# A change to a kernel

A Trainium2 kernel in Tile for eight cores. Each change is traced through the code before it is run; then its result is given, and at the end why.

## The inputs

From the reference program:

~~~python
D_MODEL = 1024
BATCH = 1
SEQ = 256
DEPTH = 2
GRID_W = 64
CTX_LEN = 256
ROPE_THETA = 10000.0
NORM_EPS = 1e-6
LB_FLOOR = 1e-30
Q_BLOCK = 128
CHUNK = 64
DA_HEADS = 4
DA_QK_DIM = 64
DA_V_DIM = 2 * DA_QK_DIM
HG_HEADS = 4
HG_K_DIM = 64
HG_V_DIM = 64
GD_HEADS = 4
GD_K_DIM = 64
GD_V_DIM = 64
GD_CONV = 3
FFN_CONV = 3
D_FF = 2816
DA_QK_W = DA_HEADS * 2 * DA_QK_DIM
DA_V_W = DA_HEADS * DA_V_DIM
HG_K_W = HG_HEADS * HG_K_DIM
HG_V_W = HG_HEADS * HG_V_DIM
GD_K_W = GD_HEADS * GD_K_DIM
GD_V_W = GD_HEADS * GD_V_DIM
MIX_W = DA_V_W + HG_V_W + GD_V_W
IN_SPLIT = (DA_QK_W, DA_QK_W, DA_V_W, HG_K_W, HG_V_W, 2 * HG_K_W, HG_V_W,
            2 * GD_K_W + GD_V_W, 2 * GD_HEADS, 2 * GD_HEADS, GD_V_W)
IN_COLS = sum(IN_SPLIT)
F32 = jnp.float32
kernel_name = "hybrid_diffattn_hgrn2_gdn_convffn_dit"
_drawn_inputs = setup_float32
def setup_float32(seed: int = 0) -> dict:
    key = jax.random.key(0)
    ks = jax.random.split(key, 24)
    def nrm(k, shape, s):
        return jax.random.normal(k, shape, F32) * s
    dt = jnp.exp(jax.random.uniform(ks[15], (DEPTH, 2, GD_HEADS), F32, math.log(1e-3), math.log(1e-1)))
    return {
        'x': nrm(ks[0], (BATCH, SEQ, D_MODEL), 1.0),
        'c': nrm(ks[1], (BATCH, D_MODEL), 1.0),
        'ctx': nrm(ks[2], (BATCH, CTX_LEN, D_MODEL), 1.0),
        'c_ctx': nrm(ks[3], (D_MODEL,), 1.0),
        'ada_w': nrm(ks[4], (DEPTH, D_MODEL, 6 * D_MODEL), 0.5 * D_MODEL ** -0.5),
        'ada_b': nrm(ks[5], (DEPTH, 6 * D_MODEL), 0.01),
        'norm_g': 1.0 + nrm(ks[6], (DEPTH, 4, D_MODEL), 0.02),
        'w_in': nrm(ks[7], (DEPTH, D_MODEL, IN_COLS), D_MODEL ** -0.5),
        'w_out': nrm(ks[8], (DEPTH, MIX_W, D_MODEL), MIX_W ** -0.5),
        'da_lambda': nrm(ks[9], (DEPTH, 4, DA_QK_DIM), 0.1),
        'da_subln_g': 1.0 + nrm(ks[10], (DEPTH, DA_V_DIM), 0.02),
        'hg_lb_logits': nrm(ks[11], (DEPTH, 2, HG_K_W), 0.1),
        'hg_norm_g': 1.0 + nrm(ks[12], (DEPTH, HG_V_DIM), 0.02),
        'gd_conv_w': nrm(ks[13], (DEPTH, GD_CONV, 2 * GD_K_W + GD_V_W), GD_CONV ** -0.5),
        'gd_a_log': jnp.log(jax.random.uniform(ks[14], (DEPTH, 2, GD_HEADS), F32, 1.0, 16.0)),
        'gd_dt_bias': dt + jnp.log(-jnp.expm1(-dt)),
        'gd_norm_g': 1.0 + nrm(ks[16], (DEPTH, GD_V_DIM), 0.02),
        'ffn_w_up': nrm(ks[17], (DEPTH, D_MODEL, 2 * D_FF), D_MODEL ** -0.5),
        'ffn_conv_w': nrm(ks[18], (DEPTH, FFN_CONV, 2 * D_FF), FFN_CONV ** -0.5),
        'ffn_conv_b': nrm(ks[19], (DEPTH, 2 * D_FF), 0.01),
        'ffn_w_down': nrm(ks[20], (DEPTH, D_FF, D_MODEL), D_FF ** -0.5),
    }
def setup_float32(seed=0):
    import zlib
    import numpy as np
    out = dict(_drawn_inputs(seed))
    spreads = {}
    factors = {'norm_g': 2.873,
     'da_lambda': 4.228,
     'da_subln_g': 8.0,
     'hg_lb_logits': 8.0,
     'hg_norm_g': 8.0,
     'gd_norm_g': 8.0,
     'ffn_conv_b': 8.0}
    for name, (base, spread) in spreads.items():
        noise = np.random.default_rng([zlib.crc32(name.encode()), seed]).standard_normal(out[name].shape)
        drawn = base * np.exp(spread * noise) if base else spread * noise
        out[name] = jnp.asarray(drawn.astype(out[name].dtype))
    for name, factor in factors.items():
        out[name] = (out[name] * factor).astype(out[name].dtype)
    return out
def setup_inputs():
    return {k: jnp.asarray(v).astype(jnp.bfloat16) for k, v in setup_float32(0).items()}
~~~

## The kernel

This version passes the check below. Parts that the changes do not touch are left out, as marked.

~~~python
# ... lines 1 to 4 stand in the diff
from concourse import mybir
BF = mybir.dt.bfloat16
F32 = mybir.dt.float32
U8 = mybir.dt.uint8
AF = mybir.ActivationFunctionType
OP = mybir.AluOpType
AX = mybir.AxisListType
G8 = [list(range(8))]
EPS = 1e-6
LEV = [1, 2, 4, 8, 16, 32, 64]
FT = [(0, 128), (128, 128), (256, 96)]
def input_shard_spec():
    ax = ("core_a", "core_b", "hbm")
    return {
        "ada_w": (None, None, ax),
        "ada_b": (None, ax),
        "ffn_w_down": (None, ax, None),
    }
def _tables():
# ... lines 24 to 28 left out
    PL = np.zeros((2, 128, 2, 256), np.float32)
# ... lines 30 to 44 left out
    rows, cols = tok // 64, tok % 64
# ... lines 46 to 62 left out
    t["mu"] = np.ascontiguousarray(mx.transpose(2, 1, 0))
    s = np.arange(128)
    t["incl"] = (s[:, None] <= s[None, :]).astype(np.float32).astype(bf)
    sel = np.zeros((128, 4, 64), np.float32)
    for R in range(8):
        for i in range(16):
            for c in range(4):
                sel[R * 16 + i, c, c * 16 + i] = 1
    t["sel"] = sel.astype(bf)
# ... lines 72 to 87 stand in the diff
    nc = tc.nc
    V, A, PE, PO, SP = nc.vector, nc.scalar, nc.tensor, nc.gpsimd, nc.sync
    pid = nc.partition_id()
    d = pid % 2
    h = pid // 2
    tabs = {k: nc.inline_tensor(v, name="tab_" + k) for k, v in _tables().items()}
    with (
        tc.sbuf_pool(name="cst", bufs=1) as cp,
        tc.sbuf_pool(name="wts", bufs=1) as wp,
        tc.sbuf_pool(name="act", bufs=1) as ap,
        tc.sbuf_pool(name="tmp", bufs=2) as tp,
        tc.psum_pool(name="psp", bufs=1) as pp,
        tc.manual_schedule(engines={mybir.EngineType.SP, mybir.EngineType.Pool}),
    ):
# ... lines 102 to 112 left out
        def ps(st=None):
            st = stream(st)
            return pp.tile([128, 512], F32, name=nm("ps"), tag="ps" + st, bufs=NB[st])
        def psb(st=None):
            st = stream(st)
            return pp.tile([128, 1024], BF, name=nm("psb"), tag="ps" + st, bufs=NB[st])
        def T(shape, dt=BF, name="t", pool=None, tag=None):
            return (pool or ap).tile(shape, dt, name=nm(name), tag=tag or name)
        def mm(out, lhsT, rhs, start=True, stop=True):
            return PE.matmul(out, lhsT, rhs, start=start, stop=stop)
        cond = cp.tile([16, 128], BF, name="cond")
        SP.dma_start(out=cond[0:8, :], in_=ins["c"][0].rearrange("(k p) -> k p", p=128))
        SP.dma_start(out=cond[8:16, :], in_=ins["c_ctx"][:].rearrange("(k p) -> k p", p=128))
        xo = ap.tile([64, 1024], BF, name="xo_in", tag="send")
        for src, r0 in ((ins["x"], 0), (ins["ctx"], 32)):
            for c in range(2):
                A.dma_start(
# ... lines 130 to 138 stand in the diff
            for hf in range(2):
                SP.dma_start(
                    out=w[:, hf * 4:hf * 4 + 4, :],
                    in_=ins["ada_w"][l].rearrange("(k p) n -> p k n", p=128)[:, hf * 4:hf * 4 + 4, :])
            adaw.append(w)
        load_ada(0)
        adab = cp.tile([12, 128], BF, name="adab")
        SP.dma_start(out=adab[:], in_=ins["ada_b"][:, :].rearrange("l (j p) -> (l j) p", p=128))
        ngr = cp.tile([64, 128], BF, name="ngr")
        SP.dma_start(out=ngr[:], in_=ins["norm_g"][:, :, :].rearrange("l m (k p) -> (l m k) p", p=128))
# ... lines 149 to 151 left out
        def load_in(l):
            wi = ins["w_in"][l].rearrange("(k p) n -> p k n", p=128)
            wa = wp.tile([128, 8, 128], BF, name=f"wa{l}", tag="wa")
            wr = wp.tile([128, 8, 128], BF, name=f"wr{l}", tag="wr")
            wg = wp.tile([128, 8, 192], BF, name=f"wg{l}", tag="wg")
            wb = wp.tile([128, 8, 322], BF, name=f"wb{l}", tag="wb")
            wab = wp.tile([128, 8, 16], BF, name=f"wab{l}", tag="wab")
# ... lines 159 to 167 stand in the diff
            wi = ins["w_in"][l].rearrange("(k p) n -> p k n", p=128)
            for j in range(2):
                SP.dma_start(out=W[l]["wa"][:, :, j * 64:j * 64 + 64], in_=wi[:, :, bass.ds(pid * 64 + 512 * j, 64)])
        def load_gate(l):
            wi = ins["w_in"][l].rearrange("(k p) n -> p k n", p=128)
            wgate = wp.tile([128, 8, 512], BF, name=f"wgate{l}", tag="wgate")
            SP.dma_start(out=wgate[:, :, 0:256], in_=wi[:, :, 2560:2816])
            SP.dma_start(out=wgate[:, :, 256:512], in_=wi[:, :, 3600:3856])
            W[l].update(wgate=wgate)
        def load_wo(l, dep=None):
# ... lines 178 to 180 left out
            for q in range(2):
                SP.dma_start(out=wo[:, q * 4:q * 4 + 4, :], in_=ins["w_out"][l].rearrange("(k p) n -> p k n", p=128)[:, q * 4:q * 4 + 4, :])
            W[l].update(wo=wo)
        def load_ffn(l, dep=None):
# ... lines 185 to 189 left out
            up = ins["ffn_w_up"][l].rearrange("(k p) n -> p k n", p=128)
            for j in range(2):
                SP.dma_start(out=wu[:, :, j * 352:j * 352 + 352], in_=up[:, :, bass.ds(pid * 352 + 2816 * j, 352)])
            for i, (o, n) in enumerate(FT):
                SP.dma_start(out=wd[0:n, i, :], in_=ins["ffn_w_down"][l, o:o + n, :])
# ... lines 195 to 209 stand in the diff
        lpb = cp.tile([128, 2, 256], BF, name="lpb")
        lbl = cp.tile([128, 2, 64], BF, name="lbl")
        gdab = cp.tile([128, 2, 2], BF, name="gdab")
        hgn = cp.tile([64, 2, 64], BF, name="hgn")
        gdn = cp.tile([64, 2, 64], BF, name="gdn")
        dan = cp.tile([64, 2, 128], BF, name="dan")
        D = SP.dma_start
        D(out=gcr[:], in_=ins["gd_conv_w"].rearrange("l j (q x) -> (l j) q x", q=3)[:, :, bass.ds(h * 64, 64)])
        load_in(0)
        def load_more(dep):
            gated(W[0]["wa"][0:1, 0, 0:1], dep)
            gated(tf[0:1, 0:1], dep)
            load_qk(0)
# ... lines 223 to 229 stand in the diff
            D(out=fcr[0:6], in_=ins["ffn_conv_w"].rearrange("l j (g x) -> (l j) g x", g=2)[:, :, bass.ds(pid * 352, 352)])
            D(out=fcr[6:8], in_=ins["ffn_conv_b"].rearrange("l (g x) -> l g x", g=2)[:, :, bass.ds(pid * 352, 352)])
# ... lines 232 to 238 stand in the diff
            load_ffn(0)
            load_in(1)
            load_qk(1)
# ... lines 242 to 249 stand in the diff
            p = ps()
# ... lines 251 to 260 stand in the diff
        PE.transpose(p0[:, 32:96], ngr[:], ident[0:64, 0:64])
        condT = cp.tile([128, 2, 8], BF, name="condT")
        V.tensor_copy(condT[:].rearrange("p w k -> p (w k)"), p0[:, 0:16])
        adabT = cp.tile([128, 12], F32, name="adabT")
        V.tensor_copy(adabT[:], p0[:, 16:28])
        ngT = cp.tile([128, 2, 4, 8], F32, name="ngT")
# ... lines 267 to 269 left out
        def conditioning(l):
            pt = ps()
            for j in range(6):
                for k in range(8):
                    mm(pt[:, j * 2:j * 2 + 2], adaw[l][:, k, j * 128:j * 128 + 128], condT[:, :, k], start=(k == 0), stop=(k == 7))
            mymod = cp.tile([128, 6, 2], F32, name=f"mymod{l}")
            V.tensor_tensor(mymod[:], pt[:, 0:12].rearrange("p (j w) -> p j w", w=2),
                            adabT[:, l * 6:l * 6 + 6].unsqueeze(2).to_broadcast([128, 6, 2]), OP.add)
            ev = cp.tile([128, 8, 12], F32, name=f"modT{l}")
# ... lines 279 to 283 left out
            for st in range(2):
                gs = cp.tile([128, 8, 2], F32, name=f"gs{l}{st}")
                V.tensor_scalar(gs[:], mod(l, 3 * st + 1), 1.0, None, OP.add)
                V.tensor_tensor(gs[:], gs[:], ngT[:, l, 2 * st, :].unsqueeze(2).to_broadcast([128, 8, 2]), OP.mult)
# ... lines 288 to 290 left out
        def gate_rows(l, st):
            g = T([128, 8, 2], F32, "gtmp", tp)
            V.tensor_tensor(g[:], mod(l, 3 * st + 2), ngT[:, l, 2 * st + 1, :].unsqueeze(2).to_broadcast([128, 8, 2]), OP.mult)
            gb = T([128, 8, 64], BF, "gbtmp", tp)
            V.tensor_copy(gb[:].rearrange("p k (w t) -> p k w t", w=2), g[:].unsqueeze(3).to_broadcast([128, 8, 2, 32]))
            pt = psb("D")
            for k in range(8):
                PE.transpose(pt[0:64, k * 128:k * 128 + 128], gb[:, k, :], ident[:])
            r = cp.tile([64, 1024], BF, name=f"gate{l}{st}")
            V.tensor_copy(r[:], pt[0:64, :])
# ... lines 301 to 313 stand in the diff
            for k in range(8):
                PE.transpose(pt[:, k * n:k * n + n], xn[0:n, k * 128:k * 128 + 128], ident[0:n, 0:n])
            return pt
        def mod_gather(l, st, n, name, pt):
            ho = T([128, 8, 64], BF, name + "o", tp)
            nw = n // 32
            tmp = T([128, 512], F32, "modtmp", tag="lab")
            gv = GS[l, st][:, :, 0:nw].unsqueeze(3).to_broadcast([128, 8, nw, 32])
            sv = mod(l, 3 * st)[:, :, 0:nw].unsqueeze(3).to_broadcast([128, 8, nw, 32])
            tv = tmp[:, 0:8 * n].rearrange("p (k w t) -> p k w t", k=8, w=nw)
            V.tensor_tensor(tv, pt[:, 0:8 * n].rearrange("p (k w t) -> p k w t", k=8, w=nw), gv, OP.mult)
            hov = ho[:].rearrange("p k t -> p (k t)")[:, 0:8 * n]
            V.tensor_tensor(hov.rearrange("p (k w t) -> p k w t", k=8, w=nw), tv, sv, OP.add)
# ... lines 327 to 340 left out
        def conv3(pv, w, n, ncol, out, bias=None):
            if bias is None:
                A.activation(out, pv, AF.Copy, scale=w(1))
            else:
                A.activation(out, pv, AF.Identity, scale=w(1), bias=bias)
            s = ncol // 256
            o3 = out.rearrange("p (s t) -> p s t", s=s)
# ... lines 348 to 366 stand in the diff
            p1 = psb("D")
            fcw = cp.tile([128, 3, 2, 8], F32, name="fcw")
            V.memset(fcw[:], 0.0)
            for i, (o, n) in enumerate(FT):
                for g in range(2):
                    PE.transpose(p1[0:n, (i * 2 + g) * 8:(i * 2 + g) * 8 + 8], fcr[:, g, o:o + n], ident[0:8, 0:8])
                V.tensor_copy(fcw[0:n, i].rearrange("p g r -> p (g r)"), p1[0:n, i * 16:i * 16 + 16])
            coef = []
            for l in range(2):
# ... lines 376 to 380 left out
                V.tensor_reduce(sm[:], pr[:], AX.X, OP.add)
                A.activation(sm[:], sm[:], AF.Exp)
                lam = T([128, 1], F32, "lam", tp)
                V.tensor_tensor(lam[:], sm[:, 0:1], sm[:, 1:2], OP.subtract)
# ... lines 385 to 397 left out
            lb1 = cp.tile([128, 64], F32, name="lb1")
            V.tensor_tensor(lb1[:], e01[:, 1, :], sme[:], OP.mult)
            lb1m = cp.tile([128, 64], F32, name="lb1m")
            V.tensor_scalar(lb1m[:], lb1[:], -1.0, 1.0, OP.mult, OP.add)
            lb1f = cp.tile([128, 64], F32, name="lb1f")
            V.tensor_scalar(lb1f[:], lb1[:], 1e-30, None, OP.max)
            return fcw, coef, lb1m, lb1f
        for l in range(2):
            w = W[l]
            lam_init = 0.8 - 0.6 * math.exp(-0.3 * l)
            hown, hTt = (hown0, hTt0) if l == 0 else mod_gather(l, 0, 64, "hT", norm_part(64))
            hP = hTt[:].rearrange("p w k r t -> p k w (r t)")
            hN = hTt[:].rearrange("p w k r (c i) -> p k w c r i", c=2)
            if l == 1:
                load_ffn(1, hTt[0:1, 0, 0, 0, 0:1])
            for j in range(4):
                PO.tensor_copy(w["wr"][:, :, j * 32:j * 32 + 32], w["wa"][:, :, (j ^ 1) * 32:(j ^ 1) * 32 + 32])
            PO.tensor_copy(w["wb"][:, :, 320:322].unsqueeze(3), w["wab"][:].rearrange("p k (a x) -> p k a x", a=2)[:, :, :, bass.ds(d * 4 + h, 1)])
# ... lines 416 to 453 stand in the diff
                mm(pR[:, 0:256], w["wr"][:, k, :], hP[:, k, 0], start=(k == 0), stop=(k == 7))
            qT = T([64, 512], BF, "qT")
            kT = T([64, 512], BF, "kT")
            t1 = T([128, 256], F32, "t1")
            t2 = T([128, 256], F32, "t2")
            V.tensor_tensor(t1[:], pA[:, 0:256], rope[:, 0, :], OP.mult)
            V.tensor_tensor(t2[:], pR[:, 0:256], rope[:, 1, :], OP.mult)
            qn_ = lambda b: qT[:, b * 256:b * 256 + 256].rearrange("p (c r i) -> p r c i", r=8, c=2)
            pv_ = lambda a: a.rearrange("p (r c i) -> p r c i", r=8, c=2)
            V.tensor_tensor(qn_(0), pv_(t1[0:64]), pv_(t2[0:64]), OP.add)
            V.tensor_tensor(kT[:, 0:256], t1[64:128], t2[64:128], OP.add)
            A.activation(qn_(1), pv_(pA[0:64, 256:512]), AF.Copy, scale=0.125)
            A.activation(kT[:, 256:512], pA[64:128, 256:512], AF.Copy)
            pg = ps("D")
            nown = 64 if l == 0 else 32
# ... lines 469 to 534 stand in the diff
                A.activation(egr[b * 64:b * 64 + 64, :], pgr[b * 64:b * 64 + 64, b * 256:b * 256 + 256], AF.Exp)
            gq, gk, gkb = (T([128, 256], BF, n) for n in ("gq", "gk", "gkb"))
            for i, dst in enumerate((gq, gk, gkb)):
                p = ps("A")
                for b in range(2):
                    for j in range(2):
                        mm(p[b * 64:b * 64 + 64, 0:256], xf[:, b * 2 + j, i * 64:i * 64 + 64], pm[:, j, :], start=(j == 0), stop=(j == 1))
                (A.copy if i == 1 else V.tensor_copy)(dst[:], p[:, 0:256])
            xt = T([128, 4, 256], BF, "xt")
            for b in range(2):
                p = ps("A")
                for c in range(2):
                    for j in range(2):
                        mm(p[:, c * 256:c * 256 + 256], pm[:, j, c * 128:c * 128 + 128], xf[:, b * 2 + j, 64:320], start=(j == 0), stop=(j == 1))
                (A.copy if b == 1 else V.tensor_copy)(xt[:, b * 2:b * 2 + 2, :].rearrange("p c e -> p (c e)"), p[:])
# ... lines 550 to 553 left out
                p = ps("A")
# ... lines 555 to 568 left out
                p = ps("A")
# ... lines 570 to 576 left out
                p = ps("A")
# ... lines 578 to 582 left out
                    py = ps("A")
# ... lines 584 to 589 left out
                    pz = ps("A")
# ... lines 591 to 612 left out
                p = ps("A")
# ... lines 614 to 618 left out
                p = ps("A")
# ... lines 620 to 624 left out
            p = ps("A")
# ... lines 626 to 629 left out
            p = ps("A")
# ... lines 631 to 634 left out
            p = ps("A")
# ... lines 636 to 644 left out
            p = ps("A")
# ... lines 646 to 649 left out
            V.tensor_tensor(qw[0:64], qg[0:64], p[0:64, 0:256], OP.subtract)
            if l == 0:
                V.tensor_tensor(qw[64:128, 128:256], qg[64:128, 128:256], p[64:128, 128:256], OP.subtract)
# ... lines 653 to 655 left out
            for b in blks:
                p = ps("A")
                for c in (2 * b, 2 * b + 1):
                    o_ = p[:, (c % 2) * 64:(c % 2) * 64 + 64]
                    mm(o_, SCT[:, c, :], uw[:, c, 0:64], start=True, stop=(c == 2))
# ... lines 661 to 690 stand in the diff
                v = lambda t: t.rearrange("p (n u x) -> p n u x", u=2, x=B)
                bv, ev = v(hb[:]), v(E[:, li, :])
                ref = bv[:, :, 0, B - 1:B]
                nb = 128 // B
                V.tensor_tensor(ev[:, :, 0, :], ref.to_broadcast([128, nb, B]), bv[:, :, 0, :], OP.subtract)
                V.tensor_tensor(ev[:, :, 1, :], bv[:, :, 1, :], ref.to_broadcast([128, nb, B]), OP.subtract)
            hb2 = r3(hb[:])
            V.tensor_tensor(r3(E[:, 7, :]), hb2[:, :, 127:128].to_broadcast([128, 2, 128]), hb2, OP.subtract)
            PO.tensor_copy(E[:, 8, :], hb[:])
            Eb = T([128, 9, 256], BF, "Eb")
            A.activation(Eb[:], E[:], AF.Exp)
            el = T([128, 2], F32, "el")
            A.activation(el[:], hb2[:, :, 127], AF.Exp)
            QE = T([128, 8, 256], BF, "QE")
            KE = T([128, 8, 256], BF, "KE")
            bl = lambda a, n: a[:].unsqueeze(1).to_broadcast([128, n, 256])
            V.tensor_tensor(KE[:], Eb[:, 0:8, :], bl(hk, 8), OP.mult)
# ... lines 708 to 747 left out
            for b in blks:
                p = ps("H")
                for c in (2 * b, 2 * b + 1):
                    o_ = p[:, (c % 2) * 64:(c % 2) * 64 + 64]
# ... lines 752 to 761 left out
            for qt in range(nch):
                lo = 0 if qt < 2 else 256
                nk = 512 - lo
                pS = ps("D")
# ... lines 766 to 771 left out
                ptp = psb("D")
# ... lines 773 to 776 left out
                pO = ps("D")
                for c in range(nk // 128):
                    mm(pO[:, 0:128], PT[:, c * 128:c * 128 + 128], vda[:, lo // 128 + c, :], start=(c == 0), stop=(c == nk // 128 - 1))
                V.reciprocal(sm[:], sm[:])
                V.tensor_tensor(sm[:], sm[:], coef[l][:], OP.mult)
                A.activation(send[:, qt, 0:128], pO[:, 0:128], AF.Copy, scale=sm[:])
            rx = T([64, 8, 256], BF, "rx", tag="Eb")
            with tc.collective(replica_groups=G8, shared_outs=[rx[:]], sems=1) as cc:
                (recv,) = cc.sems
                inc = cc.remote_dma_broadcast_einops(rx[0:nown], send[:, 0:nch, :], remote_sem=recv, rearrange="R (S i) c f -> S (c i) R f")
                cc.wait_inc(recv, inc, acquire=[rx[:]])
            sd = T([64, 4, 256], F32, "sd", tag="QE")
            rv = rx[0:nown].rearrange("p (h d) f -> p h d f", d=2)
            V.tensor_tensor(sd[0:nown], rv[:, :, 0, :], rv[:, :, 1, :], OP.add)
            sqo = T([64, 4, 256], F32, "sqo", tag="KE")
            A.activation(sqo[0:nown], sd[0:nown], AF.Square)
# ... lines 793 to 803 stand in the diff
            V.scalar_tensor_tensor(mixn[0:nown, 0:512].rearrange("p (h e) -> p h e", h=4), da_o[0:nown], 1.0 - lam_init,
                                   dan[0:nown, l, :].unsqueeze(1).to_broadcast([nown, 4, 128]), OP.mult, OP.mult)
            for i in range(2):
                th = T([64, 4, 64], F32, "th", tp)
                V.tensor_tensor(th[0:nown], sd[0:nown, :, 128 + 64 * i:192 + 64 * i], ro[0:nown, :, 2 + i:3 + i].to_broadcast([nown, 4, 64]), OP.mult)
                V.tensor_tensor(mixn[0:nown, 512 + 256 * i:768 + 256 * i].rearrange("p (h e) -> p h e", h=4), th[0:nown], gate[0:nown, i], OP.mult)
            pt = psb()
            for k in range(8):
                PE.transpose(pt[:, k * nown:k * nown + nown], mixn[0:nown, k * 128:k * 128 + 128], ident[0:nown, 0:nown])
            mT = T([128, 512], BF, "mT")
            V.tensor_copy(mT[:, 0:8 * nown], pt[:, 0:8 * nown])
            def add_normed(pm2, st):
                s2_ = T([64, 2], F32, "s2_", tp)
                junk = T([64, 1024], BF, "junk", tag="KE")
                for hf in range(2):
# ... lines 819 to 827 stand in the diff
                    V.scalar_tensor_tensor(tmp[0:nown, hs], pm2[hf][0:nown, :], rr[0:nown], GB[l, st][0:nown, hs], OP.mult, OP.mult)
                    V.tensor_tensor(xr[0:nown, hs], xr[0:nown, hs], tmp[0:nown, hs], OP.add)
            pmx = [ps(), ps()]
            for hf in range(2):
# ... lines 832 to 837 stand in the diff
                load_wo(1, fTt[0:1, 0, 0:1])
            fT = fTt[:].rearrange("p r (k c i) -> p k c r i", k=8, c=nch)
            acts = []
            for i, (o, n) in enumerate(FT):
                us = []
                for gv in range(2):
                    p = ps()
                    for k in range(8):
                        mm(nat(p, n, nt), w["wu"][:, k, gv * 352 + o:gv * 352 + o + n], fT[:, k], start=(k == 0), stop=(k == 7))
                    u = T([128, 512], F32, "fu", tag=(("cv", "cv2"), ("qk", "sq"))[gv][i % 2])
# ... lines 848 to 854 stand in the diff
            ff = T([128, 4, 1024], BF, "ff", tag="bigA")
            for c in range(nch):
                for hf in range(2):
                    p = ps()
                    for i, (o, n) in enumerate(FT):
                        mm(p[:], acts[i][0:n, c * 128:c * 128 + 128], w["wd"][0:n, i, hf * 512:hf * 512 + 512], start=(i == 0), stop=(i == 2))
                    (A.copy if hf else V.tensor_copy)(ff[:, c, hf * 512:hf * 512 + 512], p[:])
# ... lines 862 to 864 left out
                inc = cc.remote_dma_broadcast_einops(rf[:, 0:nch, :], ff[:, 0:nch, :], remote_sem=recv, rearrange="R (S i) c f -> S (R i) c f")
                cc.wait_inc(recv, inc, acquire=[rf[:]])
            pf = [ps(), ps()]
# ... lines 868 to 874 stand in the diff
            xa = T([32, 8, 512], BF, "xa", tag=("bigA", "bigB")[hf])
            with tc.collective(replica_groups=G8, shared_outs=[xa[:]], sems=1) as cc:
                (recv,) = cc.sems
                inc = cc.remote_dma_broadcast_einops(xa[:], xb[:, hf * 512:hf * 512 + 512], remote_sem=recv, repeat="R p c -> S p R c")
                cc.wait_inc(recv, inc, acquire=[xa[:]])
            for c in range(2):
                (SP if c else A).dma_start(
                    out=outs[0][0, c * 128:c * 128 + 128, hf * 512:hf * 512 + 512].rearrange("(r i) f -> i r f", i=16),
                    in_=xa[c * 16:c * 16 + 16, :, :])
~~~

## The check

Each version is built for the chip and then run in the instruction-level simulator with its race detector on. The run must end, and the outputs must be finite and agree with the reference within bounds. A version can fail by a data race, a semaphore race, a deadlock, NaN or inf, wrong values, a read of memory that it has not written, or a refusal by the build. The simulator fills memory that was never written with NaN and refuses most reads of bytes that still belong to an earlier tile. Tile gives a tile its slot at its first write; tiles of one tag take their slots in the order in which the code first writes them, while other ready work may be reordered; a deadlock over slots is found when the kernel is built.

## Change 1, to the kernel above

~~~diff
--- before.py
+++ after.py
@@ -1,4 +1,5 @@
 import math
+from contextlib import ExitStack
 import numpy as np
 import ml_dtypes
 import concourse.bass as bass
@@ -72,16 +73,17 @@
     ds = np.zeros((2, 128, 2), np.float32)
     ds[0, :, 0] = 1
     ds[1, :, 1] = -1
-    tb = np.zeros((2, 128, 1536), np.float32)
+    tb = np.zeros((2, 128, 2048), np.float32)
     tb[:, :, 0:512] = PM.reshape(2, 128, 512)
     tb[:, :, 512:1024] = PN.reshape(2, 128, 512)
-    tb[:, :, 1024:1152] = t["ident"].astype(np.float32)
-    tb[:, :, 1152:1280] = t["incl"].astype(np.float32)
-    tb[:, :, 1280:1536] = sel.reshape(128, 256)
-    tf = np.zeros((2, 128, 1026), np.float32)
-    tf[:, :, 0:512] = PL.reshape(2, 128, 512)
-    tf[:, :, 512:1024] = t["rope"].reshape(128, 512)
-    tf[:, :, 1024:1026] = ds
+    tb[:, :, 1024:1536] = PL.reshape(2, 128, 512)
+    tb[:, :, 1536:1664] = t["ident"].astype(np.float32)
+    s = np.arange(128)
+    tb[:, :, 1664:1792] = np.where(s[:, None] <= s[None, :], 3e38, -1e30)
+    tb[:, :, 1792:2048] = sel.reshape(128, 256)
+    tf = np.zeros((2, 128, 514), np.float32)
+    tf[:, :, 0:512] = t["rope"].reshape(128, 512)
+    tf[:, :, 512:514] = ds
     tu = np.concatenate([mh.reshape(128, -1), mx.reshape(128, -1), t["mu"].reshape(128, -1)], 1)
     return {"tb": tb.astype(bf), "tf": tf, "tu": np.ascontiguousarray(tu)}
 def kernel(tc, ins, outs):
@@ -130,9 +132,9 @@
                     out=xo[r0 + c * 16:r0 + c * 16 + 16, :],
                     in_=src[0, bass.ds(pid * 16 + c * 128, 16), :],
                 )
-        tb = cp.tile([128, 1536], BF, name="tb")
-        A.dma_start(out=tb[:, 1024:1280], in_=tabs["tb"][0, :, 1024:1280])
-        ident = tb[:, 1024:1152]
+        tb = cp.tile([128, 2048], BF, name="tb")
+        A.dma_start(out=tb[:, 1536:1792], in_=tabs["tb"][0, :, 1536:1792])
+        ident = tb[:, 1536:1664]
         adaw = []
         def load_ada(l):
             w = wp.tile([128, 8, 768], BF, name=f"adaw{l}", tag="adaw")
@@ -159,9 +161,9 @@
             for j in range(3):
                 SP.dma_start(out=wg[:, :, j * 64:j * 64 + 64], in_=wi[:, :, bass.ds(h * 64 + (2816 + 256 * j), 64)])
             SP.dma_start(out=wb[:, :, 0:128], in_=wi[:, :, bass.ds(h * 128 + 1024, 128)])
-            SP.dma_start(out=wb[:, :, 128:192], in_=wi[:, :, bass.ds(h * 64 + 1536, 64)])
-            SP.dma_start(out=wb[:, :, 192:256], in_=wi[:, :, bass.ds(d * 256 + h * 64 + 2048, 64)])
-            SP.dma_start(out=wb[:, :, 256:320], in_=wi[:, :, bass.ds(h * 64 + 1792, 64)])
+            SP.dma_start(out=wb[:, :, 192:256], in_=wi[:, :, bass.ds(h * 64 + 1536, 64)])
+            SP.dma_start(out=wb[:, :, 256:320], in_=wi[:, :, bass.ds(d * 256 + h * 64 + 2048, 64)])
+            SP.dma_start(out=wb[:, :, 128:192], in_=wi[:, :, bass.ds(h * 64 + 1792, 64)])
             SP.dma_start(out=wab[:], in_=wi[:, :, 3584:3600])
             W[l].update(wa=wa, wr=wr, wg=wg, wb=wb, wab=wab)
         def load_qk(l):
@@ -195,15 +197,15 @@
             W[l].update(wu=wu, wd=wd)
         fcr = cp.tile([8, 2, 352], BF, name="fcr")
         gcr = cp.tile([6, 3, 64], BF, name="gcr")
-        tf = cp.tile([128, 1026], F32, name="tf")
+        tf = cp.tile([128, 514], F32, name="tf")
         tu = cp.tile([128, 2240], U8, name="tu")
         pm = tb[:, 0:512].rearrange("p (j t) -> p j t", j=2)
         pn = tb[:, 512:1024].rearrange("p (j t) -> p j t", j=2)
-        incl = tb[:, 1152:1280]
-        sel = tb[:, 1280:1536].rearrange("p (c t) -> p c t", c=4)
-        pl = tf[:, 0:512].rearrange("p (j t) -> p j t", j=2)
-        rope = tf[:, 512:1024].rearrange("p (j t) -> p j t", j=2)
-        dsel = tf[:, 1024:1026]
+        pl = tb[:, 1024:1536].rearrange("p (j t) -> p j t", j=2)
+        capm = tb[:, 1664:1792]
+        sel = tb[:, 1792:2048].rearrange("p (c t) -> p c t", c=4)
+        rope = tf[:, 0:512].rearrange("p (j t) -> p j t", j=2)
+        dsel = tf[:, 512:514]
         mh = tu[:, 0:448].rearrange("p (l t) -> p l t", l=7)
         mx = tu[:, 448:1344].rearrange("p (l t) -> p l t", l=7)
         mu = tu[:, 1344:2240].rearrange("p (l t) -> p l t", l=7)
@@ -223,7 +225,7 @@
             D(out=tf[:], in_=tabs["tf"][bass.ds(d, 1)].squeeze(0))
             D(out=gdab[:, :, 0], in_=ins["gd_a_log"][:, bass.ds(d, 1), bass.ds(h, 1)].rearrange("l a b -> (l a b)").partition_broadcast(128))
             D(out=gdab[:, :, 1], in_=ins["gd_dt_bias"][:, bass.ds(d, 1), bass.ds(h, 1)].rearrange("l a b -> (l a b)").partition_broadcast(128))
-            D(out=tb[:, 0:1024], in_=tabs["tb"][bass.ds(d, 1)].squeeze(0)[:, 0:1024])
+            D(out=tb[:, 0:1536], in_=tabs["tb"][bass.ds(d, 1)].squeeze(0)[:, 0:1536])
             D(out=tu[:], in_=tabs["tu"][:, :])
             D(out=lbl[:], in_=ins["hg_lb_logits"][:, bass.ds(d, 1), bass.ds(h * 64, 64)].rearrange("l a e -> l (a e)").partition_broadcast(128))
             D(out=lpb[:], in_=ins["da_lambda"].rearrange("l a e -> l (a e)").partition_broadcast(128))
@@ -232,7 +234,7 @@
             D(out=hgn[:], in_=ins["hg_norm_g"][:, :].partition_broadcast(64))
             D(out=gdn[:], in_=ins["gd_norm_g"][:, :].partition_broadcast(64))
             D(out=dan[:], in_=ins["da_subln_g"][:, :].partition_broadcast(64))
-            D(out=tb[:, 1280:1536], in_=tabs["tb"][0, :, 1280:1536])
+            D(out=tb[:, 1792:2048], in_=tabs["tb"][0, :, 1792:2048])
             load_gate(0)
             load_ada(1)
             load_wo(0)
@@ -242,8 +244,15 @@
             load_gate(1)
         mhalf = cp.tile([128, 16], F32, name="mhalf")
         PO.memset(mhalf[:], -0.5)
-        def rsqrt(out, in_, n, cols=1):
-            PO.tensor_tensor(out, in_, mhalf[0:n, 0:cols], OP.pow)
+        epst = cp.tile([128, 1], F32, name="epst")
+        V.memset(epst[:], EPS)
+        def rsqrt(out, in_, n, scale):
+            A.activation(in_, in_, AF.Ln, scale=scale, bias=epst[0:n])
+            return A.activation(out, in_, AF.Exp, scale=-0.5)
+        def use_set(name, after):
+            with tc.issue_after(after.ins):
+                return A.preload_act_table_set(name)
+        LNEXP, SILU = "natural_log_exp_and_others", "silu_and_others"
         wz = cp.tile([128, 256], BF, name="wz")
         V.memset(wz[:], 0.0)
         def warm(n, width=256):
@@ -251,10 +260,8 @@
             for _ in range(n):
                 mm(p[:, 0:width], wz[:, 0:128], wz[:, 0:width])
         warm(26)
-        sg = T([16, 128], F32, "condsg")
-        A.activation(sg[:], cond[:], AF.Sigmoid)
         condb = T([16, 128], BF, "condb")
-        V.tensor_tensor(condb[:], sg[:], cond[:], OP.mult)
+        A.activation(condb[:], cond[:], AF.Silu)
         p0 = psb()
         PE.transpose(p0[:, 0:16], condb[:], ident[0:16, 0:16])
         PE.transpose(p0[:, 16:28], adab[:], ident[0:12, 0:12])
@@ -301,13 +308,16 @@
             GB[l, st] = r
         xr = ap.tile([64, 1024], F32, name="xr")
         V.tensor_copy(xr[:], xo[:])
-        def norm_part(n):
+        def norm_part(n, first=False):
             ss = T([64, 1], F32, "ss", tp)
             junk = T([64, 1024], BF, "junk", tag="KE")
             A.activation(junk[0:n], xr[0:n], AF.Square, accum_out=ss[0:n])
-            V.tensor_scalar(ss[0:n], ss[0:n], 1.0 / 1024, EPS, OP.mult, OP.add)
             rs = T([64, 1], F32, "rs", tp)
-            rsqrt(rs[0:n], ss[0:n], n)
+            if first:
+                V.tensor_scalar(ss[0:n], ss[0:n], 1.0 / 1024, EPS, OP.mult, OP.add)
+                PO.tensor_tensor(rs[0:n], ss[0:n], mhalf[0:n, 0:1], OP.pow)
+            else:
+                use_set(SILU, rsqrt(rs[0:n], ss[0:n], n, 1.0 / 1024))
             xn = T([64, 1024], BF, "xn", tag="QE")
             V.tensor_scalar(xn[0:n], xr[0:n], rs[0:n], None, OP.mult)
             pt = psb("D")
@@ -348,19 +358,18 @@
             p3 = pv.rearrange("p (s t) -> p s t", s=s)
             V.scalar_tensor_tensor(o3[:, :, 1:256], p3[:, :, 0:255], w(0), o3[:, :, 1:256], OP.mult, OP.add)
             V.scalar_tensor_tensor(o3[:, :, 0:255], p3[:, :, 1:256], w(2), o3[:, :, 0:255], OP.mult, OP.add)
-        xn0 = norm_part(64)
+        xn0 = norm_part(64, True)
         conditioning(0)
         hown0, hTt0 = mod_gather(0, 0, 64, "hT", xn0)
         load_more(hown0[0:1, 0, 0:1])
         p1 = psb()
         PE.transpose(p1[:, 64:70], gcr[:].rearrange("r q e -> r (q e)")[:, 0:128], ident[0:6, 0:6])
-        PE.transpose(p1[0:64, 70:76], gcr[:, 2, :], ident[0:6, 0:6])
+        for b in range(2):
+            PE.transpose(p1[b * 64:b * 64 + 64, 70:76], gcr[:, 2, :], ident[0:6, 0:6])
         gcw = cp.tile([128, 2, 6], F32, name="gcw")
         V.tensor_copy(gcw[:, 0, :], p1[:, 64:70])
-        V.tensor_copy(gcw[0:64, 1, :], p1[0:64, 70:76])
-        negA = cp.tile([128, 2], F32, name="negA")
-        A.activation(negA[:], gdab[:, :, 0], AF.Exp)
-        V.tensor_scalar(negA[:], negA[:], -1.0, None, OP.mult)
+        V.tensor_copy(gcw[:, 1, :], p1[:, 70:76])
+        expA = cp.tile([128, 2], F32, name="expA")
         dtb = cp.tile([128, 2], F32, name="dtb")
         V.tensor_copy(dtb[:], gdab[:, :, 1])
         def late_consts():
@@ -416,38 +425,36 @@
             pA, pR, pG1, pG2 = ps("D"), ps("D"), ps("H"), ps("H")
             nat = lambda t, n, m=512: t[0:n, 0:m].rearrange("p (c r i) -> p c r i", r=8, i=16)
             for wb_ in range(2):
-                for pg_, n_, o_ in ((pG1, 128, 0), (pG2, 64, 128)):
-                    for k in range(8):
-                        mm(pg_[0:n_, wb_ * 256:wb_ * 256 + 256].rearrange("p (c r i) -> p c r i", c=2, r=8), w["wg"][:, k, o_:o_ + n_], hN[:, k, wb_], start=(k == 0), stop=(k == 7))
+                for k in range(8):
+                    mm(pG1[:, wb_ * 256:wb_ * 256 + 256].rearrange("p (c r i) -> p c r i", c=2, r=8), w["wg"][:, k, 0:128], hN[:, k, wb_], start=(k == 0), stop=(k == 7))
+                for k in range(8):
+                    mm(pG2[wb_ * 64:wb_ * 64 + 64, 0:256].rearrange("p (c r i) -> p c r i", c=2, r=8), w["wg"][:, k, 128:192], hN[:, k, wb_], start=(k == 0), stop=(k == 7))
             pB = [ps("A") for _ in range(4)]
             for c in range(4):
                 for k in range(8):
                     mm(pB[c][:, 0:322], hP[:, k, c // 2, (c % 2) * 128:(c % 2) * 128 + 128], w["wb"][:, k, :], start=(k == 0), stop=(k == 7))
+            cv = T([128, 512], F32, "cv")
+            cv2 = T([128, 256], F32, "cv2")
+            conv3(pG1[:], lambda j: gcw[:, 0, l * 3 + j:l * 3 + j + 1], 128, 512, cv[:])
+            conv3(pG2[:, 0:256], lambda j: gcw[:, 1, l * 3 + j:l * 3 + j + 1], 128, 256, cv2[:])
+            qks = T([128, 512], BF, "qks")
+            vs = T([128, 256], BF, "vs")
+            po_ = lambda t: t.rearrange("p (r c i) -> p r c i", r=8, c=2)
+            no_ = lambda t: t.rearrange("p (c r i) -> p r c i", r=8, c=2)
+            for b in range(2):
+                ws = slice(b * 256, b * 256 + 256)
+                A.activation(po_(qks[:, ws]), no_(cv[:, ws]), AF.Silu)
+            A.activation(po_(vs[:]), no_(cv2[:]), AF.Silu)
             vda = T([128, 4, 128], BF, "vda")
-            qfz = T([128, 4, 128], F32, "qfz")
+            zf = T([128, 4, 128], F32, "qfz")
             sgm = T([128, 4, 128], F32, "sgm")
+            qkh = T([128, 4, 128], BF, "qkh")
             xf = T([128, 4, 320], BF, "xf")
-            ab = T([128, 4, 2], F32, "ab")
             for c in range(4):
-                A.activation(sgm[:, c, :], pB[c][:, 128:256], AF.Sigmoid)
-                V.tensor_copy(qfz[:, c, 0:64], pB[c][:, 128:192])
-                V.tensor_copy(ab[:, c, :], pB[c][:, 320:322])
-                V.tensor_copy(vda[:, c, :], pB[c][:, 0:128])
-                V.tensor_copy(xf[:, c, 256:320], pB[c][:, 256:320])
-            beta = T([128, 4], F32, "beta")
-            A.activation(beta[:], ab[:, :, 1], AF.Sigmoid)
-            cv = T([128, 512], F32, "cv")
-            cv2 = T([64, 512], F32, "cv2")
-            conv3(pG1[:], lambda j: gcw[:, 0, l * 3 + j:l * 3 + j + 1], 128, 512, cv[:])
-            conv3(pG2[0:64, :], lambda j: gcw[0:64, 1, l * 3 + j:l * 3 + j + 1], 64, 512, cv2[:])
-            qks = T([128, 512], BF, "qks")
-            vs = T([64, 512], BF, "vs")
-            for wb_ in range(2):
-                ws = slice(wb_ * 256, wb_ * 256 + 256)
-                po_ = lambda t: t[:, ws].rearrange("p (r c i) -> p r c i", r=8, c=2)
-                no_ = lambda t: t[:, ws].rearrange("p (c r i) -> p r c i", r=8, c=2)
-                A.activation(po_(qks), no_(cv), AF.Silu)
-                A.activation(po_(vs), no_(cv2), AF.Silu)
+                V.tensor_copy(zf[:, c, 0:66], pB[c][:, 256:322])
+                A.activation(qkh[:, c, 0:64], pB[c][:, 192:256], AF.Silu)
+                V.tensor_copy(xf[:, c, 256:320], pB[c][:, 128:192])
+                A.copy(vda[:, c, :], pB[c][:, 0:128])
             for k in range(8):
                 mm(pA[:].rearrange("p (w t) -> p w t", w=2), w["wa"][:, k, :], hP[:, k], start=(k == 0), stop=(k == 7))
             for k in range(8):
@@ -469,66 +476,77 @@
             for k in range(8):
                 mm(pg[0:nown, :], hown[:, k, 0:nown], w["wgate"][:, k, :], start=(k == 0), stop=(k == 7))
             gate = T([64, 2, 4, 64], F32, "gate")
-            A.activation(gate[0:nown].rearrange("p a b e -> p (a b e)"), pg[0:nown, :], AF.Silu)
+            last_silu = A.activation(gate[0:nown].rearrange("p a b e -> p (a b e)"), pg[0:nown, :], AF.Silu)
             for i, gn in enumerate((hgn, gdn)):
                 V.tensor_tensor(gate[0:nown, i], gate[0:nown, i], gn[0:nown, l, :].unsqueeze(1).to_broadcast([nown, 4, 64]), OP.mult)
             send = T([128, 4, 256], BF, "send")
             pt = psb("A")
             pt2 = psb("A")
             for c in range(4):
+                b, j = c // 2, c % 2
                 PE.transpose(pt[:, c * 128:c * 128 + 128], qks[:, c * 128:c * 128 + 128], ident[:])
-                PE.transpose(pt2[:, c * 64:c * 64 + 64], vs[:, c * 128:c * 128 + 128], ident[0:64, 0:64])
-            qk = T([128, 4, 2, 64], F32, "qk")
-            V.tensor_copy(qk[:].rearrange("p c a e -> p (c a e)"), pt[:, 0:512])
+            for j in range(2):
+                PE.transpose(pt2[:, j * 128:j * 128 + 128], vs[:, j * 128:j * 128 + 128], ident[:])
+            es = ExitStack()
+            es.enter_context(tc.issue_after(use_set(LNEXP, last_silu).ins))
+            if l == 0:
+                A.activation(expA[:], gdab[:, :, 0], AF.Exp)
+            def logsig(dst, src, tmp):
+                A.activation(tmp, src, AF.Abs)
+                A.activation(tmp, tmp, AF.Exp, scale=-1.0)
+                A.activation(tmp, tmp, AF.Ln, bias=1.0)
+                V.scalar_tensor_tensor(dst, src, 0.0, tmp, OP.min, OP.subtract)
+            V.tensor_scalar(zf[:, :, 64], zf[:, :, 64], dtb[:, l:l + 1], -1.0, OP.add, OP.mult)
+            lsab = T([128, 4, 2], F32, "lsab")
+            tab_ = T([128, 4, 2], F32, "tab_")
+            logsig(lsab[:], zf[:, :, 64:66], tab_[:])
+            la = T([128, 4], F32, "la")
+            V.tensor_scalar(la[:], lsab[:, :, 0], expA[:, l:l + 1], None, OP.mult)
+            beta = T([128, 4], F32, "beta")
+            A.activation(beta[:], lsab[:, :, 1], AF.Exp)
+            la2 = T([128, 2, 2, 2], BF, "la2")
+            V.tensor_copy(la2[:, 0].rearrange("p b j -> p (b j)"), la[:])
+            V.tensor_tensor(la2[:, 1].rearrange("p b j -> p (b j)"), la[:], la2[:, 0].rearrange("p b j -> p (b j)"), OP.subtract)
+            pgr, pgc = ps("A"), ps("A")
+            for cc_ in range(2):
+                for j in range(2):
+                    mm(pgc[:, cc_ * 4:cc_ * 4 + 4].rearrange("p (a b) -> p a b", a=2), pl[:, j, cc_ * 128:cc_ * 128 + 128], la2[:, :, :, j], start=(j == 0), stop=(j == 1))
+            for b in range(2):
+                for j in range(2):
+                    for hl in range(2):
+                        mm(pgr[:, b * 256:b * 256 + 256], la2[:, hl, b, j:j + 1].to_broadcast([128, 128]), pl[:, j, :], start=(j + hl == 0), stop=(j + hl == 2))
             sq = T([128, 4, 2, 64], F32, "sq")
-            A.activation(sq[:], qk[:], AF.Square)
+            A.activation(sq[:].rearrange("p c a e -> p (c a e)"), pt[:, 0:512], AF.Square)
             ssq = T([128, 4, 2], F32, "ssq")
             V.tensor_reduce(ssq[:], sq[:], AX.X, OP.add)
-            V.tensor_scalar(ssq[:], ssq[:], EPS, None, OP.add)
             rsq = T([128, 4, 2], F32, "rsq")
-            rsqrt(rsq[:].rearrange("p c a -> p (c a)"), ssq[:].rearrange("p c a -> p (c a)"), 128, 8)
+            rsqrt(rsq[:], ssq[:], 128, 1.0)
             rkb = T([128, 4], F32, "rkb")
             V.tensor_tensor(rkb[:], rsq[:, :, 1], beta[:], OP.mult)
-            V.tensor_scalar(rsq[:, :, 0], rsq[:, :, 0], 0.125, None, OP.mult)
             bc = lambda a: a.unsqueeze(2).to_broadcast([128, 4, 64])
-            V.tensor_tensor(xf[:, :, 0:64], qk[:, :, 0, :], bc(rsq[:, :, 0]), OP.mult)
-            V.tensor_tensor(xf[:, :, 64:128], qk[:, :, 1, :], bc(rsq[:, :, 1]), OP.mult)
-            V.tensor_tensor(xf[:, :, 128:192], qk[:, :, 1, :], bc(rkb[:]), OP.mult)
-            V.tensor_tensor(xf[:, :, 192:256], pt2[:, 0:256].rearrange("p (c e) -> p c e", c=4), bc(beta[:]), OP.mult)
-            ax_ = T([128, 4], F32, "ax")
-            V.tensor_scalar(ax_[:], ab[:, :, 0], dtb[:, l:l + 1], None, OP.add)
-            aa = T([128, 4], F32, "aa")
-            V.scalar_tensor_tensor(aa[:], ax_[:], -1.0, ax_[:], OP.mult, OP.max)
-            A.activation(aa[:], aa[:], AF.Exp, scale=-1.0)
-            A.activation(aa[:], aa[:], AF.Ln, bias=1.0)
-            V.scalar_tensor_tensor(aa[:], ax_[:], 0.0, aa[:], OP.max, OP.add)
-            la = T([128, 4], F32, "la")
-            V.tensor_scalar(la[:], aa[:], negA[:, l:l + 1], None, OP.mult)
-            lab = T([128, 4, 128], F32, "lab")
-            PO.tensor_copy(lab[:], la[:].unsqueeze(2).to_broadcast([128, 4, 128]))
-            pgr, pgc = ps("A"), ps("A")
+            pq = pt[:, 0:512].rearrange("p (c a e) -> p c a e", c=4, a=2)
+            V.tensor_tensor(xf[:, :, 64:128], pq[:, :, 1, :], bc(rsq[:, :, 1]), OP.mult)
+            V.tensor_tensor(xf[:, :, 128:192], pq[:, :, 1, :], bc(rkb[:]), OP.mult)
             for b in range(2):
-                for j in range(2):
-                    mm(pgr[:, b * 256:b * 256 + 256], lab[:, b * 2 + j, :], pl[:, j, :], start=(j == 0), stop=(j == 1))
-                for cc_ in range(2):
-                    for j in range(2):
-                        c = b * 2 + cc_
-                        mm(pgc[:, c:c + 1], pl[:, j, cc_ * 128:cc_ * 128 + 128], la[:, b * 2 + j:b * 2 + j + 1], start=(j == 0), stop=(j == 1))
-            gcol = T([128, 4], F32, "gcol")
-            V.tensor_copy(gcol[:], pgc[:, 0:4])
+                V.tensor_tensor(xf[:, b * 2:b * 2 + 2, 192:256], pt2[:, 0:256].rearrange("p (j b e) -> p b j e", j=2, b=2)[:, b], beta[:, b * 2:b * 2 + 2].unsqueeze(2).to_broadcast([128, 2, 64]), OP.mult)
+            V.scalar_tensor_tensor(xf[:, :, 0:64], pq[:, :, 0, :], 0.125, bc(rsq[:, :, 0]), OP.mult, OP.mult)
+            ngcol = T([128, 4], F32, "gcol")
+            pgcv = pgc[:, 0:8].rearrange("p (c a b) -> p c a b", c=2, a=2)
+            ngv = ngcol[:].rearrange("p (b c) -> p c b", c=2)
+            V.tensor_scalar(ngv, pgcv[:, :, 0, :], -1.0, None, OP.mult)
+            V.tensor_tensor(ngv, ngv, pgcv[:, :, 1, :], OP.subtract)
             dec = T([128, 4, 128], F32, "dec")
             pgr3 = pgr[:].rearrange("p (c t) -> p c t", c=4)
+            V.tensor_tensor(dec[:], pgr3, capm.unsqueeze(1).to_broadcast([128, 4, 128]), OP.min)
+            decb = T([128, 4, 128], BF, "decb")
             for c in range(4):
-                V.tensor_scalar(dec[:, c, :], pgr3[:, c, :], gcol[:, c:c + 1], 0.0, OP.subtract, OP.min)
-            decb = T([128, 4, 128], BF, "decb")
-            A.activation(decb[:], dec[:], AF.Exp)
-            V.tensor_tensor(decb[:], decb[:], incl[:].unsqueeze(1).to_broadcast([128, 4, 128]), OP.mult)
+                A.activation(decb[:, c, :], dec[:, c, :], AF.Exp, bias=ngcol[:, c:c + 1])
             egc = T([128, 4], F32, "egc")
-            A.activation(egc[:], gcol[:], AF.Exp)
+            A.activation(egc[:], ngcol[:], AF.Exp, scale=-1.0)
             egl = T([128, 4], F32, "egl")
             A.activation(egl[:], pgr3[:, :, 127], AF.Exp)
             kde = T([128, 4], F32, "kde")
-            V.tensor_tensor(kde[:], pgr3[:, :, 127], gcol[:], OP.subtract)
+            V.tensor_tensor(kde[:], pgr3[:, :, 127], ngcol[:], OP.add)
             A.activation(kde[:], kde[:], AF.Exp)
             egr = T([128, 256], BF, "egr")
             for b in range(2):
@@ -661,30 +679,34 @@
                     if c != 2:
                         mm(o_, gb_(qw, c), SG[c], start=False, stop=True)
                 A.copy(oo[:, 2 * b:2 * b + 2, 64:128], p[:, 0:128].rearrange("p (c e) -> p c e", e=64))
-            qkh = T([128, 4, 128], BF, "qkh")
-            V.tensor_tensor(qkh[:, :, 0:64], qfz[:, :, 0:64], sgm[:, :, 0:64], OP.mult)
             lf = T([128, 4, 64], F32, "lf")
-            s2 = sgm[:, :, 64:128]
+            tk = T([128, 4, 64], F32, "tk")
+            s2 = sgm[:, :, 0:64]
+            logsig(lf[:], zf[:, :, 0:64], tk[:])
+            A.activation(s2, lf[:], AF.Exp)
             KS = float(2.0 ** 40)
             if l == 0:
                 V.tensor_scalar(qkh[:, :, 64:128], s2, -1.0, 1.0, OP.mult, OP.add)
                 V.tensor_scalar(lf[:], s2, 1e-30, None, OP.add)
             else:
                 b4 = lambda a: a[:].unsqueeze(1).to_broadcast([128, 4, 64])
-                tk = T([128, 4, 64], F32, "tk")
                 V.tensor_scalar(tk[:], s2, -1.0, 1.0, OP.mult, OP.add)
                 V.tensor_tensor(qkh[:, :, 64:128], tk[:], b4(lb1m), OP.mult)
                 V.tensor_tensor(lf[:], s2, b4(lb1m), OP.mult)
                 V.tensor_tensor(lf[:], lf[:], b4(lb1f), OP.add)
             A.activation(lf[:], lf[:], AF.Ln, scale=KS)
             V.tensor_scalar(lf[:], lf[:], -40.0 * math.log(2.0), None, OP.add)
+            lf2 = T([128, 2, 4, 64], BF, "lf2")
+            V.tensor_copy(lf2[:, 0], lf[:])
+            V.tensor_tensor(lf2[:, 1], lf[:], lf2[:, 0], OP.subtract)
             hq, hk = T([128, 256], BF, "hq"), T([128, 256], BF, "hk")
             hb = T([128, 256], F32, "hb")
-            for i, (src, mat, dst) in enumerate(((lf, pl, hb), (qkh[:, :, 0:64], pm, hq), (qkh[:, :, 64:128], pm, hk))):
+            for i, (srcs, mat, dst) in enumerate((((lf2[:, 0], lf2[:, 1]), pl, hb), ((qkh[:, :, 0:64],), pm, hq), ((qkh[:, :, 64:128],), pm, hk))):
                 p = ps("H")
                 for b in range(2):
-                    for j in range(2):
-                        mm(p[b * 64:b * 64 + 64, 0:256], src[:, b * 2 + j, :], mat[:, j, :], start=(j == 0), stop=(j == 1))
+                    jobs = [(src, j) for src in srcs for j in range(2)]
+                    for n_, (src, j) in enumerate(jobs):
+                        mm(p[b * 64:b * 64 + 64, 0:256], src[:, b * 2 + j, :], mat[:, j, :], start=(n_ == 0), stop=(n_ == len(jobs) - 1))
                 (A.copy if i == 2 else V.tensor_copy)(dst[:], p[:, 0:256])
             E = T([128, 9, 256], F32, "E")
             for li, B in enumerate(LEV):
@@ -793,11 +815,9 @@
             so = T([64, 4, 4], F32, "so")
             V.tensor_reduce(so[0:nown].rearrange("p h s -> p (h s)"), sqo[0:nown].rearrange("p h (s e) -> p (h s) e", e=64), AX.X, OP.add)
             V.tensor_tensor(so[0:nown, :, 0], so[0:nown, :, 0], so[0:nown, :, 1], OP.add)
-            V.tensor_scalar(so[0:nown, :, 0:1], so[0:nown, :, 0:1], 1.0 / 128, EPS, OP.mult, OP.add)
-            V.tensor_scalar(so[0:nown, :, 2:4], so[0:nown, :, 2:4], 1.0 / 64, EPS, OP.mult, OP.add)
-            V.tensor_copy(so[0:nown, :, 1], so[0:nown, :, 0])
+            V.tensor_scalar(so[0:nown, :, 0:1], so[0:nown, :, 0:1], 0.5, None, OP.mult)
             ro = T([64, 4, 4], F32, "ro")
-            rsqrt(ro[0:nown].rearrange("p h s -> p (h s)"), so[0:nown].rearrange("p h s -> p (h s)"), nown, 16)
+            rsqrt(ro[0:nown], so[0:nown], nown, 1.0 / 64)
             mixn = T([64, 1024], BF, "mixn", tag="sgm")
             da_o = T([64, 4, 128], F32, "da_o", tag="qfz")
             V.tensor_tensor(da_o[0:nown], sd[0:nown, :, 0:128], ro[0:nown, :, 0:1].to_broadcast([nown, 4, 128]), OP.mult)
@@ -819,9 +839,8 @@
                     A.activation(junk[0:nown, hf * 512:hf * 512 + 512], pm2[hf][0:nown, :], AF.Square, accum_out=s2_[0:nown, hf:hf + 1])
                 s1_ = T([64, 1], F32, "s1_", tp)
                 V.tensor_tensor(s1_[0:nown], s2_[0:nown, 0:1], s2_[0:nown, 1:2], OP.add)
-                V.tensor_scalar(s1_[0:nown], s1_[0:nown], 1.0 / 1024, EPS, OP.mult, OP.add)
                 rr = T([64, 1], F32, "rr", tp)
-                rsqrt(rr[0:nown], s1_[0:nown], nown)
+                rsqrt(rr[0:nown], s1_[0:nown], nown, 1.0 / 1024)
                 tmp = T([64, 1024], F32, "xtmp", tag="E")
                 for hf in range(2):
                     hs = slice(hf * 512, hf * 512 + 512)
@@ -832,6 +851,7 @@
                 for k in range(8):
                     mm(pmx[hf][0:nown, :], mT[:, k * nown:k * nown + nown], w["wo"][:, k, hf * 512:hf * 512 + 512], start=(k == 0), stop=(k == 7))
             add_normed(pmx, 0)
+            es.close()
             _, fTt = mod_gather(l, 1, nown, "fT", norm_part(nown))
             nt = nch * 128
             if l == 0:
@@ -848,7 +868,7 @@
                     conv3(p[0:n, 0:nt], lambda j: fcw[0:n, i, gv, l * 3 + j:l * 3 + j + 1], n, nt, u[0:n, 0:nt], bias=fcw[0:n, i, gv, 6 + l:7 + l])
                     us.append(u)
                 sl_ = T([128, 512], F32, "fsl", tag=("lab", "dec")[i % 2])
-                A.activation(sl_[0:n, 0:nt], us[0][0:n, 0:nt], AF.Silu)
+                last_silu = A.activation(sl_[0:n, 0:nt], us[0][0:n, 0:nt], AF.Silu)
                 a_ = T([128, 512], BF, f"fa{i}")
                 V.tensor_tensor(a_[0:n, 0:nt], sl_[0:n, 0:nt], us[1][0:n, 0:nt], OP.mult)
                 acts.append(a_)
@@ -868,7 +888,8 @@
             for hf in range(2):
                 for c in range(nch):
                     mm(pf[hf][0:nown, :], sel[:, c, 0:nown], rf[:, c, hf * 512:hf * 512 + 512], start=(c == 0), stop=(c == nch - 1))
-            add_normed(pf, 1)
+            with tc.issue_after(use_set(LNEXP, last_silu).ins):
+                add_normed(pf, 1)
         xb = ap.tile([32, 1024], BF, name="xb")
         V.tensor_copy(xb[:], xr[0:32])
         for hf in range(2):
~~~

### Trace

1. Hunks in order.
- Import of `ExitStack`.
- Tables: `tb` 1536→2048 columns (PM, PN, PL, ident, a cap mask, sel), `tf` 1026→514.
- The `ident` load moves to 1536:1792.
- `load_in`: the `wb` column order changes.
- Views `pl`, `capm`, `sel`, `rope`, `dsel`, with their DMAs.
- `epst`, a new `rsqrt` by Ln/Exp, `use_set`; `condb` by Silu.
- `norm_part(first)`.
- `gcw` filled on 128 partitions; `expA` for `negA`.
- Projections: `pG2` packed by window; conv moved up; `zf`, `qkh`, `xf` evacuations.
- Gates: `logsig`, `la2`, `pgc`/`pgr`, `pt` read straight from PSUM, `dec` by cap.
- HGRN part: `lf2` split and four-matmul groups.
- `so`/`ro`, `add_normed`, `es.close()`, FFN `last_silu`, the last `use_set`.

2. Do the table columns agree with the loads? Writes are PM 0:512, PN 512:1024, PL 1024:1536, ident 1536:1664, cap 1664:1792, sel 1792:2048. The ACT load takes 1536:1792, SP takes 0:1536 for `d`, then 1792:2048. Every column of 2048 is loaded once, under the views that read it. `tf` holds rope 0:512 and ds 512:514, matching both views. PL becomes bf16; its filling lines are left out, but `pl` sits in the place of a cumulative matrix, so 0/1 entries are likely, not proven.

3. `wb` order: q (1536) at 192:256, f (2048 + d*256) at 256:320, v (1792) at 128:192, a/b at 320:322. Readers: `zf[:, c, 0:66]` takes 256:322, so f in 0:64, a in 64, b in 65. `qkh` takes Silu of 192:256, equal to the old q times sigmoid(q). `xf[:, c, 256:320]` takes 128:192, v. All consistent.

4. `rsqrt`: `activation(in_, in_, Ln, scale, bias=epst[0:n])`, then Exp with -0.5, giving (scale*x+eps)^-0.5. `epst` is memset before use. For `so`, the column-0 sum times 0.5 at scale 1/64 is the old 1/128; column 1 is written by the reduce, so nothing unwritten is read. For `ssq` the scale is 1 and eps is unchanged. The first norm keeps the Pool pow with `mhalf[0:n, 0:1]`.

5. `gcw`: two transposes of `gcr[:, 2, :]` land at partitions 0:64 and 64:128, columns 70:76. The Trainium skill's PSUM page says a 2-byte transpose writes pairs as words; 70*2 = 140 bytes is a multiple of 4 and the count 6 is even, so each lands at its address. Both halves are written before `gcw[:, 1, :]` copies them.

6. `pG2`: window 0 accumulates in partitions 0:64, window 1 in 64:128, same 256 columns. Does the second start flag erase the first group? The groups use different quadrants, and the first group is finished anyway. `conv3` with ncol=256 gives s=1; shifts stay inside one window. `cv2` shrinks inside a tag whose FFN tile is [128,512].

7. `vs` is [(b e), pos]. Transpose j=0 puts positions 0..127 in `pt2[:, 0:128]`, ordered (b, e); j=1 in 128:256. The view `(j b e) -> b j e` at `[:, b]` gives [128,2,64], meeting `xf[:, b*2:b*2+2]` and `beta[:, b*2:b*2+2]`. For b=1, j=1: columns 192:256, xf row 3, beta 3. Right.

8. `logsig`: min(x,0) − ln(1+exp(−|x|)). Column 64 is first made −(a+dt), so `lsab[...,0]` is −softplus and `la` = that times `expA`, the old product with `negA`. `beta` = exp(logsig(b)). `expA` is written at l=0 only, before both uses, and kept in a constants pool.

9. `pgc`: rhs `la2[:, :, :, j]` is [128, hl, b], four columns. cc_=0 writes 0:4, cc_=1 writes 4:8, groups one after the other. The second start clears bits, not data, and group one gets no more matmuls. `ngv` puts −hi−lo at column b*2+cc. `pgr`: for b=0 the order is (0,0) start, (0,1), (1,0), (1,1) stop. The stationary operand is a broadcast with step 0. Does TensorE take it? The skill's tensor page gives the fast-load column step as −1,023 to 1,024 elements, which admits 0.

10. `dec` = min(pgr, capm). 3e38 is below bf16's largest value, so it stays finite; masked places become −1e30, and Exp with bias `ngcol` saturates to 0. For s ≤ t the result is exp(G_t − G_s), at most about 1, since both use the same `la2`; losing the clamp at 0 costs only rounding. `kde` = pgr127 + ngcol and `egc` with scale −1 keep their signs. One PSUM operand per VectorE instruction throughout, including `pq` beside `bc(rsq)`.

11. PSUM slots of tag psA: `pt` and `pt2` now stay live while `pgc`, then `pgr`, are first written. Could that be a cycle? `NB` is left out. The last readers of `pt`/`pt2` need `rsq` and `beta`, which come from `pt`, `zf` and `expA`, none from `pgr`. So even with two slots `pt` and `pt2` drain first. The following `gq` tile needs `xf`, which is complete by then. No cycle appears.

12. `issue_after`: edges run from LNEXP's preload to ACT instructions traced later, and the preload follows `last_silu`, which needs only `pg`. Nothing before it depends on a later ACT instruction. `norm_part(nown)` comes after `es.close()`, and its SILU preload follows its own Exp. An earlier Silu moved behind the preload is a question of table loads: the skill says a compiler pass puts a load before each activation that needs one.

13. HGRN: `lf2` is written from `lf` before the group. jobs = (hi,0),(hi,1),(lo,0),(lo,1): start at 0, stop at 3. The other sources have two jobs. `sgm[:, :, 0:64]` is written by Exp before reading. `tk` serves as temporary, then is rewritten at l=1. The hi/lo split keeps roughly 16 bits, consistent across the differences taken from `hb`.

14. Space: `tb` +1024 B, `tf` −2048 B, `lf2` +1024 B, `vs` −512 B; small tiles come and go. No growth of note.

15. Weighing: hidden lines might still name `gcol`, `incl` or `ab`; the printed users were all converted. The riskiest new access is `pt` held in PSUM past the `pgr`/`pgc` writes, closed by `rsqrt(rsq[:], ssq[:], 128, 1.0)` and `beta` needing neither. Next come the step-0 stationary operand and the precision of the bf16 splits. The forecast is a pass.

Verdict before the run: it passes the check (chance of passing: 80 in 100).

### Result

The version passed the check.

## Why change 1 passed

A near version failed with a data race:

~~~text
concourse.bass_interp.WorkerRaceCondition: Worker process crashed during simulation: 1 (exit code 1), 2 (exit code 1), 3 (exit code 1), 4 (exit code 1), 5 (exit code 1), 6 (exit code 1), 7 (exit code 1), 8 (exit code 1)
[cut]
~~~

From that version to this one:

~~~diff
--- before.py
+++ after.py
@@ -486,8 +486,6 @@
                 b, j = c // 2, c % 2
                 PE.transpose(pt[:, c * 128:c * 128 + 128], qks[:, c * 128:c * 128 + 128], ident[:])
-            for c in range(4):
-                b, j = c // 2, c % 2
-                hb_ = slice(b * 64, b * 64 + 64)
-                PE.transpose(pt2[:, c * 64:c * 64 + 64], vs[hb_, j * 128:j * 128 + 128], ident[hb_, hb_])
+            for j in range(2):
+                PE.transpose(pt2[:, j * 128:j * 128 + 128], vs[:, j * 128:j * 128 + 128], ident[:])
             es = ExitStack()
             es.enter_context(tc.issue_after(use_set(LNEXP, last_silu).ins))
@@ -530,5 +528,6 @@
             V.tensor_tensor(xf[:, :, 64:128], pq[:, :, 1, :], bc(rsq[:, :, 1]), OP.mult)
             V.tensor_tensor(xf[:, :, 128:192], pq[:, :, 1, :], bc(rkb[:]), OP.mult)
-            V.tensor_tensor(xf[:, :, 192:256], pt2[:, 0:256].rearrange("p (c e) -> p c e", c=4), bc(beta[:]), OP.mult)
+            for b in range(2):
+                V.tensor_tensor(xf[:, b * 2:b * 2 + 2, 192:256], pt2[:, 0:256].rearrange("p (j b e) -> p b j e", j=2, b=2)[:, b], beta[:, b * 2:b * 2 + 2].unsqueeze(2).to_broadcast([128, 2, 64]), OP.mult)
             V.scalar_tensor_tensor(xf[:, :, 0:64], pq[:, :, 0, :], 0.125, bc(rsq[:, :, 0]), OP.mult, OP.mult)
             ngcol = T([128, 4], F32, "gcol")
~~~

The place nearest to breaking is the write of `pt2`, the PSUM bank that takes the transposed `vs`.

`vs` now holds window 0 on partitions 0 to 63 and window 1 on 64 to 127. The near version transposed each half on its own: `PE.transpose(pt2[:, c * 64:c * 64 + 64], vs[hb_, j * 128:j * 128 + 128], ident[hb_, hb_])`. For c = 0 and 1 the operands start at partition 0, for c = 2 and 3 at 64. Those are two row tiles of the array, and all four write one bank over the same 128 output partitions.

The rule comes from the Trainium skill's PSUM page: different row tiles may not access one bank at the same time, and software must keep them apart. Queue order alone does not, and no wait stands between these transposes. The message is cut and, as printed, gives only `WorkerRaceCondition` on workers 1 to 8, with no pair. The lines that differ touch nothing but these transposes and the view that reads `pt2`, which leaves c = 0 or 1 against c = 2 or 3.

The passing line, `PE.transpose(pt2[:, j * 128:j * 128 + 128], vs[:, j * 128:j * 128 + 128], ident[:])`, reads all 128 partitions both times, so there is one row tile. Before the change `vs` had 64 partitions and `ident[0:64, 0:64]`, so every transpose started at row 0.

On a chip. No chip run of this version is shown, and a pass in the simulator leaves that open.

The trace in hindsight. One detail is false: step 11 counts `expA` among the sources of `rsq` and `beta`, but `rsq` comes from `pt` and `beta` from `zf`, and only `la` uses `expA`; the argument about slots stands without it. Step 7 decided the layout: its columns (192:256 for b = 1, j = 1) recount correctly. It did not ask which row tile each transpose of the two-half `vs` uses, so the trace never examined the real risk, which the code's full-height transposes avoid. Step 6 asked about start flags in `pG2` but not about two matmuls at once; its halves differ in column tile, which the PSUM page allows in one bank. Step 9 drew the legality of a step-0 stationary operand from a fast-load condition, a guess that the simulator pass supports for the checker alone. Step 11 rested on `NB`, step 2 on the filling of `PL`, and step 15 on hidden uses of `gcol`, `incl` and `ab`; the result shows no fault there in the simulator.

To carry over. When a change packs data onto two partition halves, check the start partition of every matmul or transpose that reads one half: if two of one tiling mode that start in different row tiles write one quadrant of one PSUM bank, queue order does not separate them.
